# A change to a kernel

A Trainium2 kernel in raw Bass. Each change is traced through the code before it is run; then its result is given, and at the end why.

## The inputs

From the reference program:

~~~python
D_MODEL = 1024
BATCH = 1
SEQ = 256
DEPTH = 2
D_MIX = D_MODEL
SSD_INNER = D_MIX // 2
SSD_HEAD_DIM = 64
SSD_HEADS = SSD_INNER // SSD_HEAD_DIM
SSD_GROUPS = 2
SSD_STATE = 128
SSD_CONV = 4
SSD_CHUNK = 128
SSD_XBC = SSD_INNER + 2 * SSD_GROUPS * SSD_STATE
POOL_WIDTH = D_MIX // 4
POOL_GROUPS = 4
POOL_GROUP_DIM = POOL_WIDTH // POOL_GROUPS
ATTN_WIDTH = D_MIX - SSD_INNER - POOL_WIDTH
ATTN_HEAD_DIM = 64
ATTN_HEADS = ATTN_WIDTH // ATTN_HEAD_DIM
ROPE_DIM = ATTN_HEAD_DIM // 4
ROPE_THETA = 500000.0
MOBA_BLOCK = 256
MOBA_TOPK = 3
MOBA_QCHUNK = 64
D_FF = 2816
RMS_EPS = 1e-6
OFF_Z = 0
OFF_XBC = OFF_Z + SSD_INNER
OFF_DT = OFF_XBC + SSD_XBC
OFF_POOL = OFF_DT + SSD_HEADS
OFF_Q = OFF_POOL + POOL_WIDTH
OFF_K = OFF_Q + ATTN_WIDTH
OFF_V = OFF_K + ATTN_WIDTH
IN_COLS = OFF_V + ATTN_WIDTH
GRID_W = 64
CTX_LEN = 256
HEAD_DIM = 64
N_HEADS_A = 8
N_KV_A = 2
N_HEADS_B = 8
N_KV_B = 2
G_A = N_HEADS_A // N_KV_A
G_B = N_HEADS_B // N_KV_B
QA = N_HEADS_A * HEAD_DIM
def setup_inputs(seed=0):
    out = dict(first_inputs(seed))
    for name, value in second_inputs(seed + 1).items():
        if name != "x":
            out[name + "_2"] = value
    return out
def setup_inputs(seed=0):
    import zlib
    import numpy as np
    out = dict(_drawn_inputs(seed))
    spreads = {}
    factors = {'conv_b': 4.274,
     'ctx_2': 6.201,
     'ada_b_2': 4.182,
     'norm1_g_2': 3.318,
     'norm2_g_2': 3.616,
     'qnorm_a_2': 8.0,
     'knorm_a_2': 8.0,
     'qnorm_b_2': 8.0,
     'knorm_b_2': 8.0,
     'sink_b_2': 8.0}
    for name, (base, spread) in spreads.items():
        noise = np.random.default_rng([zlib.crc32(name.encode()), seed]).standard_normal(out[name].shape)
        drawn = base * np.exp(spread * noise) if base else spread * noise
        out[name] = jnp.asarray(drawn.astype(out[name].dtype))
    for name, factor in factors.items():
        out[name] = (out[name] * factor).astype(out[name].dtype)
    return out
~~~

## The kernel

This version passes the check below. Parts that the changes do not touch are left out, as marked.

~~~python
from contextlib import ExitStack, contextmanager
import numpy as np
import concourse.bass as bass
from concourse import mybir
F32 = mybir.dt.float32
F32R = mybir.dt.float32r
ACT = mybir.ActivationFunctionType
ALU = mybir.AluOpType
AX = mybir.AxisListType.X
P = 128
S = 256
NT = S // P
D = 1024
# ... lines 14 to 18 left out
FC = 256
FB = FC // P
N1 = F1 // FC
NX = FE // FC
NM = NE * NX
GC = 512
PIECE = 2048
EPS = 1e-6
# ... lines 27 to 32 left out
TALL = NE - len(CAPS)
MID = TALL - 1
NWIDE = MID
SLOTS = sum(CAPS)
OFFS = tuple(sum(CAPS[:i]) for i in range(len(CAPS)))
LAST = NE - 1
# ... lines 39 to 109 left out
    def loop(self, engine, label, turns, start=0):
        before = dict(self.count)
# ... lines 112 to 119 left out
def moe_order():
    kinds = "MM" + "NM" * 11 + "M" + "NNN" + "N" + "NNNW" * 13 + "NNW" + "LLW" + "LW" * 11 + "LWW"
    of = {"W": iter([(r, j) for r in range(NWIDE) for j in range(NX)]), "M": iter([(MID, j) for j in range(NX)]),
# ... lines 123 to 140 left out
HOME = [n % 3 if n < FIRST else (n - FIRST + 3) % RAWS for n in range(len(PIECES))]
# ... lines 142 to 147 left out
def build(nc, T, out, mods, kept):
    ctx = ExitStack()
    with ctx:
        def sb(name, shape, dt=F32):
            return ctx.enter_context(nc.sbuf_tensor(name, shape, dt))
# ... lines 153 to 158 left out
        sem = Sems()
# ... lines 160 to 162 left out
        d_hi, d_lo = sb("d_hi", [P, PIECE], F32R), sb("d_lo", [P, PIECE], F32R)
        x_hi, x_lo = sb("x_hi", [P, KD, S], F32R), sb("x_lo", [P, KD, S], F32R)
        ht_hi, ht_lo = sb("ht_hi", [P, FB, S], F32R), sb("ht_lo", [P, FB, S], F32R)
        res = sb("res", [P, NT, D])
        xn = sb("xn", [P, NT, D])
        gbc = sb("gbc", [P, D])
        gcol = sb("gcol", [P, 4, KD])
# ... lines 170 to 175 stand in the diff
        warm = sb("warm", [P, 4])
        ARENA = 9504
        shared_at = -(-nc.sbuf_base // 32) * 32
        arena = sb("arena", [P, ARENA])
        mod = sb("mod", [P, KD, S])
        cmask = sb("cmask", [P, 2 * P])
        qmask = sb("qmask", [P, 3 * P])
# ... lines 183 to 186 left out
        def over(name, at, shape, dt=F32):
# ... lines 188 to 202 left out
        psum = ctx.enter_context(nc.psum_tensor("psum", [P, 8, 512], F32))
        Y = psum[:, 0:4, :].rearrange("p (t h) n -> p t (h n)", t=NT)
# ... lines 205 to 216 left out
        w2_hi = over("w2_hi", 0, [P, PIECE], F32R)
        w2_lo = over("w2_lo", 4 * PIECE, [P, PIECE], F32R)
        ht2_hi = over("ht2_hi", 4 * 7168, [P, FB, S], F32R)
        ht2_lo = over("ht2_lo", 4 * (7168 + FB * S), [P, FB, S], F32R)
# ... lines 221 to 258 left out
        qsq, ksq = area(6144, NT * 1024), area(8192, 1024)
# ... lines 260 to 267 left out
        rms = small[:, 160:208]
        ctx_rms = rms[:, 32:40]
# ... lines 270 to 284 left out
        before, count_to = rpart(0, P), rpart(P, P)
# ... lines 286 to 301 left out
        BH = P // 2
# ... lines 303 to 331 left out
        def _(sp):
            seen = Seen()
            def piece(j, src, dst, free=None):
                free = free or f"split{j}"
                sp.wait_ge(sem[free], seen(free))
                sp.sem_inc(sem["past_wait"], 1)
                sp.dma_start(dst, src).then_inc(sem[f"raw{j}"], 16)
# ... lines 339 to 350 left out
            def ffn(label, wg, wu, wd, after, ada=None, loaded=False, halved=False):
                if halved:
                    for j in range(2):
                        sp.wait_ge(sem[f"split{j}"], seen(f"split{j}"))
                        for i, w in enumerate((wg, wu)):
                            sp.dma_start(raw[:, j, i * D:(i + 1) * D].rearrange("p (k n) -> p k n", n=FC),
                                         kview(w)[:, 4 * j:4 * j + 4, 0:FC]).then_inc(sem[f"raw{j}"], 16)
                    gate_up(wg, wu, FC)
                elif not loaded:
                    gate_up(wg, wu, 0)
                    gate_up(wg, wu, FC)
                if ada is None:
                    with seen.loop(sp, label, N1 - 2) as i:
                        gate_up(wg, wu, i * FC + 2 * FC)
                        down(wd, i * FC)
# ... lines 366 to 372 stand in the diff
                            sp.wait_ge(sem[f"ada_acc{q}"], seen(f"ada_acc{q}"))
                            sp.sem_inc(sem["past_wait"], 1)
                            sp.dma_start(adaw[:, q], kview(ada[0])[:, :, bass.ds(i * 2 * AC + (ada[1] * 8 + q) * AC, AC)]
                                         ).then_inc(sem[f"ada_in{q}"], 16)
                            gate_up(wg, wu, i * 2 * FC + (2 + q) * FC)
                            down(wd, i * 2 * FC + q * FC)
                    gate_up(wg, wu, (N1 - 1) * FC)
                    down(wd, (N1 - 3) * FC)
                sp.dma_start(xn[:].rearrange("p t n -> p (t n)").rearrange("p (b n) -> p b n", n=D),
                             wd[(N1 - 1) * FC:N1 * FC, :].rearrange("(b p) n -> p b n", p=P)).then_inc(sem["last_in"], 16)
                after[0]()
                down(wd, (N1 - 2) * FC)
                seen("split2")
                after[1]()
            def layer(l):
                W = {k: T[k][l] for k in ("ff1_w_gate", "ff1_w_up", "ff1_w_down", "w_in", "w_out",
                                          "ff2_w_gate", "ff2_w_up", "ff2_w_down")}
                ffn("sp_ff1", W["ff1_w_gate"], W["ff1_w_up"], W["ff1_w_down"],
                    [lambda: plain(W["w_in"], *IN_UNITS[0]), lambda: plain(W["w_in"], *IN_UNITS[1])],
                    ada=(T["ada_w_2"][l], 0, 1), loaded=l > 0, halved=l == 0)
# ... lines 393 to 402 left out
                if l + 1 < DEPTH:
                    first = [lambda: gate_up(T["ff1_w_gate"][l + 1], T["ff1_w_up"][l + 1], 0),
                             lambda: gate_up(T["ff1_w_gate"][l + 1], T["ff1_w_up"][l + 1], FC)]
                else:
                    first = [lambda: plain(T["attn_w_in_2"][0], 0, GC), lambda: plain(T["attn_w_in_2"][0], GC, GC)]
                ffn("sp_ff2", W["ff2_w_gate"], W["ff2_w_up"], W["ff2_w_down"], first, ada=(T["ada_w_2"][l], 1, 2))
            sp.dma_start(res[:], T["x"][0].rearrange("(t p) n -> p t n", p=P)).then_inc(sem["x_in"], 16)
# ... lines 410 to 432 left out
            for n, (what, c) in enumerate(PIECES):
# ... lines 434 to 440 left out
                to, arrived = raws[HOME[n]], sem[f"m_raw{HOME[n]}"]
# ... lines 442 to 459 left out
        def _(pool):
            seen = Seen()
            seen.count["ada_row"] = 2
            M = mods
            def bc(row, n=P):
                return row.unsqueeze(0).broadcast_to([n, row.shape[0]])
            def load(dst, src, name="consts"):
                pool.dma_start(dst, src, allow_slow_non_contiguous=True).then_inc(sem[name], 16)
# ... lines 468 to 472 left out
            nc.gpsimd.memset(epsc[:, 0:1], EPS).then_inc(sem["pool_zero"], 1)
            nc.gpsimd.memset(epsc[:, 1:2], 4 * EPS).then_inc(sem["pool_zero"], 1)
# ... lines 475 to 499 left out
            def link(ins):
                ins.then_inc(sem["pool_step"], 1)
                pool.wait_ge(sem["pool_step"], seen("pool_step"))
# ... lines 503 to 505 left out
            def columns(cols):
                gains_in()
# ... lines 508 to 514 stand in the diff
                W = T["pool_w"][l]
                pool.wait_ge(sem["uq_out"], seen("uq_out"))
# ... lines 517 to 519 left out
                src, dst = a, b
                link(nc.gpsimd.tensor_copy(um[:], a[:, :, PAD:n]))
                for g in range(4):
# ... lines 523 to 529 left out
                    src, dst = dst, src
                nc.gpsimd.tensor_tensor(um[:], pm[:], um[:], ALU.subtract).then_inc(sem["pooled"], 1)
            def mixer_loads(l):
                for dst, src in [(convw, T["conv_w"][l].rearrange("j (c p) -> p j c", p=P)),
# ... lines 534 to 538 left out
                    pool.dma_start(dst, src, allow_slow_non_contiguous=True).then_inc(sem["mix_par"], 16)
            for l in range(DEPTH):
# ... lines 541 to 549 left out
                for c in range(2):
                    pool.dma_start(crow[c], T["ada_b_2"][0][bass.ds(l * D + c * GC, GC)].unsqueeze(0)).then_inc(sem["ctx_bias"], 16)
# ... lines 552 to 556 left out
                for c in range(2):
                    pool.wait_ge(sem["ctx_row"], seen("ctx_row", 2))
                    pool.sem_inc(sem["past_wait"], 1)
                    pool.dma_start(M[0, 0, bass.ds(l * D + c * GC, GC)].unsqueeze(0), crow[c]).then_inc(sem["ctx_stored"], 16)
# ... lines 561 to 596 left out
        def _(pe):
# ... lines 598 to 600 left out
            pe.sem_inc(sem["d_done"], 1)
            par = [0]
            def mm3(o, xh, xl, wh, wl, start, last):
                pe.matmul(o, xh, wh, start=start, stop=False, skip_group_check=True)
                pe.matmul(o, xh, wl, start=False, stop=False, skip_group_check=True)
                return pe.matmul(o, xl, wh, start=False, stop=last, skip_group_check=True)
# ... lines 607 to 621 left out
            def plain_tok(outs, n, c0=0, w=None, last=True, rows=False):
                w = w or n
                wh, wl = wview(n)
                for t in range(NT):
# ... lines 626 to 630 left out
                    if rows and t == 0:
                        ins.then_inc(sem["y0"], 1)
# ... lines 633 to 635 left out
            def plain_tr(outs, n, last=True):
                wh, wl = wview(n)
# ... lines 638 to 650 left out
            def gate_up():
                split_in()
                b = par[0]
                for t in range(NT):
                    for k in range(KD):
                        x_in(k)
                        wh, wl = (w[:, b, :, k * FC:(k + 1) * FC] for w in (a_hi, a_lo))
                        ins = mm3(psum[:, 4 + t, :].rearrange("p (a n) -> p a n", n=FC),
                                  x_hi[:, k, t * P:(t + 1) * P], x_lo[:, k, t * P:(t + 1) * P],
# ... lines 660 to 671 stand in the diff
                pe.wait_ge(sem["ht"], seen("ht"))
                for t in range(NT):
                    ins = down_tile(t, d_hi, d_lo, ht_hi, ht_lo, first, False)
                ins.then_inc(sem["d_done"], 1)
            def last_downs():
# ... lines 677 to 684 left out
                down_tile(0, d_hi, d_lo, ht_hi, ht_lo, False, False)
                pe.wait_ge(sem["ht"], seen("ht"))
# ... lines 687 to 695 stand in the diff
                    for t in range(NT):
                        for k in range(4 * half, 4 * half + 4):
                            if t == 0:
                                x_in(k)
                            wh, wl = (w[:, 0, :, k * FC:(k + 1) * FC] for w in (a_hi, a_lo))
                            ins = mm3(psum[:, 4 + t, :].rearrange("p (a n) -> p a n", n=FC),
# ... lines 702 to 718 left out
            def ffn(label, n, ada=False, halved=False):
                if halved:
                    first_gate_up()
                else:
                    gate_up()
                turn_hidden()
                gate_up(); down(True)
                if ada:
                    column_sum(0)
                turn_hidden()
                with seen.loop(pe, label, (n - 3) // 2 - ada):
                    for q in range(2):
                        gate_up(); down(False)
                        if ada:
                            column_sum(1 - q)
                        turn_hidden()
                if ada:
                    gate_up(); down(False); column_sum(1); turn_hidden()
                    gate_up(); down(False); turn_hidden()
                for _ in range((n - 3) % 2):
                    gate_up(); down(False); turn_hidden()
                gate_up()
                last_downs()
# ... lines 742 to 768 left out
            def moe_gather():
# ... lines 770 to 772 left out
                for r in range(TALL, NE):
                    i = r - TALL
                    _, at = tall(r)
                    for t in range(NT):
                        of = twice[:, t].rearrange("p a n -> p (a n)") if r == LAST else onehot[t][:, at]
                        b, o = (6 + i // 2, (i % 2) * S) if i < 4 else (3, 0)
                        ins = pe.transpose(psum[0:summed(r), b, o + t * P:o + (t + 1) * P], of, ident[:])
                for r in range(TALL, NE):
                    rows, at = tall(r)
# ... lines 782 to 907 left out
            def to_x(busy=0, after=5, step=1):
                keep_busy(TB, busy)
                for t in range(NT):
                    pe.wait_ge(sem["xn_ready"], seen("xn_ready"))
                    for k in range(KD):
                        if t and k == KD // 2:
                            pe.wait_ge(sem["xn_ready"], seen("xn_ready"))
                        ins = pe.transpose(psum[:, k // 2, (k % 2) * S + t * P:(k % 2) * S + (t + 1) * P],
                                           xn[:, t, k * P:(k + 1) * P], ident[:])
                        if t and k % 2:
                            ins.then_inc(sem["xt_psum"], 1)
                keep_busy(TB, after)
                fresh[0] = step
            def event(name):
                pe.wait_ge(sem[name], seen(name))
# ... lines 923 to 1137 left out
        def _(act):
# ... lines 1139 to 1141 left out
            def go(*a, **k):
                return nc.scalar.activation(*a, **k)
            def link(ins):
                ins.then_inc(sem["act_step"], 1)
                act.wait_ge(sem["act_step"], seen("act_step"))
            def event(name):
                act.wait_ge(sem[name], seen(name))
            def unit():
                act.wait_ge(sem["a_done"], seen("a_done"))
            def unit_skip():
                seen("a_done")
            def split_piece(j, n=PIECE):
                if j == 0:
                    act.wait_ge(sem["a_done"], seen("a_free"))
                act.wait_ge(sem[f"raw{j}"], seen(f"raw{j}", 16))
                go(a_hi[:, par[0], j, 0:n], raw[:, j, 0:n], ACT.Copy).then_inc(sem["hi"], 1)
                par[0] ^= j
# ... lines 1159 to 1161 left out
            def split_half(j):
# ... lines 1163 to 1165 left out
                go(a_hi[:, 0, :, j * D:(j + 1) * D], raw[:, j, :].rearrange("p (i n) -> p i n", n=D), ACT.Copy).then_inc(sem["hi"], 1)
                par[0] ^= j
            def split_d():
                act.wait_ge(sem["d_done"], seen("d_free"))
                act.wait_ge(sem["raw2"], seen("raw2", 16))
                go(d_hi[:], raw[:, 2, :], ACT.Copy).then_inc(sem["hi"], 1)
            def hidden_hi():
                event("t_psum")
                go(ht_hi[:].rearrange("p b s -> p (b s)"), TB, ACT.Copy).then_inc(sem["ht_hi"], 1)
            def period(u, ahead, last=False):
# ... lines 1176 to 1180 left out
                go(sg[:, 0, :], psum[:, 4, 0:FC], ACT.Silu).then_inc(sem["sg0"], 1)
                if u:
                    split_d()
                if last:
                    seen("d_free")
                    act.wait_ge(sem["last_in"], seen("last_in", 16))
                    go(w2_hi[:], xn[:].rearrange("p t n -> p (t n)"), ACT.Copy).then_inc(sem["hi"], 1)
                unit()
                go(sg[:, 1, :], psum[:, 5, 0:FC], ACT.Silu).then_inc(sem["sg1"], 1)
            def ffn(label, n, nxt, split=False):
                period(0, None if split else PIECE)
                with seen.loop(act, label, (n - 2) // 2):
                    for _ in range(2):
                        period(1, PIECE)
                if n % 2:
                    period(1, PIECE)
                period(1, nxt, True)
                table(ACT.Sqrt)
                for t in range(NT):
                    at = slice(t * P, (t + 1) * P)
                    event("t_psum")
                    go(ht2_hi[:, :, at], TB.rearrange("p (b s) -> p b s", s=S)[:, :, at], ACT.Copy).then_inc(sem["ht_hi"], 1)
                    if t == 0:
                        split_piece(0)
            def table(func):
                c = 1 + (ACT.Sqrt, ACT.Silu, ACT.Exp).index(func)
                go(warm[:, c:c + 1], warm[:, 0:1], func)
            def root(t, width, double):
# ... lines 1209 to 1236 stand in the diff
                event("scale")
                for k in range(KD):
                    if k % 2 == 0:
                        event("xt_psum")
                    both = dict(bias=gcol[:, 1, k:k + 1], scale=gcol[:, 3, k:k + 1])
                    ins = go(x_hi[:, k, :], psum[:, k // 2, (k % 2) * S:(k % 2) * S + S], ACT.Identity, **both)
                    if shifted and k % 2:
                        ins = go(mod[:, k, :], psum[:, k // 2, (k % 2) * S:(k % 2) * S + S], ACT.Identity, **both)
                    ins.then_inc(sem["x_hi"], 1)
            def mixer():
# ... lines 1247 to 1286 left out
                go(zs, psum[:, 0:2, :], ACT.Silu).then_inc(sem["z_out"], 1)
# ... lines 1288 to 1299 left out
                go(xn[:, :, 512:768], MB.rearrange("p (t n) -> p t n", t=NT), ACT.Copy).then_inc(sem["pool_out"], 1)
# ... lines 1301 to 1305 left out
                for t in range(NT):
                    ins = go(xsd[:, t, :], xdt[:, t, :], ACT.Square, accum_out=st[:, 0, t:t + 1])
                link(ins)
                for t in range(NT):
                    root(t, SSD_IN, False)
                to_x(False)
                split_a()
# ... lines 1313 to 1320 stand in the diff
                    split_half(1)
# ... lines 1322 to 1338 stand in the diff
            for t in range(NT):
                for v in range(2):
# ... lines 1341 to 1344 left out
            go(qsq3[:, :, 0:512], qq[:, :, 0:512], ACT.Square).then_inc(sem["q_out"], 1)
# ... lines 1346 to 1353 left out
            unit()
            to_x()
            split_a(4 * 256)
            for t in range(NT):
                go(q5[:, t, 1, 1], heads(psum[:, 4 + t, 0:256]), ACT.Copy)
            go(vk[:, 2:4, P:2 * P], psum[:, 4:6, 384:512], ACT.Copy)
# ... lines 1360 to 1366 stand in the diff
                ins = go(kk[:, 0:2, y * P:(y + 1) * P], psum[:, b:b + 2, 0:P], ACT.Copy)
# ... lines 1368 to 1374 stand in the diff
            blocks = psum[:, 0:4, :].rearrange("p b (h s) -> p (b h) s", s=S)
            go(x_hi[:, 0:4, :], blocks[:, 0:4], ACT.Copy).then_inc(sem["qk_hi2"], 1)
# ... lines 1377 to 1379 left out
            def exps(p):
                act.wait_ge(sem["amax2"], p + 1)
                h = heads_of(p)
                for v in range(2):
                    n = 2 * p + v
                    go(prob2[p % 2][:, v, :], psum[:, 2 * (p % 2) + v, :], ACT.Exp, scale=rms[:, h][:, v:v + 1], bias=sm2[:, 1, n:n + 1],
                       accum_out=sm2[:, 2, n:n + 1]).then_inc(sem["probs2"], 1)
# ... lines 1387 to 1397 left out
            def values_out(n, half=None):
                k, q, at = out_of(n, half)
                act.wait_ge(sem["pv2_psum"], 2 * n + (1 if half == 0 else 2))
                go(out_t[64:P, k, q], psum[64:P, 5 if half else 7, at].rearrange("p (g q) -> p g q", q=P), ACT.Copy).then_inc(sem["out_v1"], 1)
            def out_hi(k, done):
                act.wait_ge(sem["out_v1"], done)
                act.wait_ge(sem["out_v0"], done)
# ... lines 1405 to 1416 left out
            table(ACT.Sqrt)
            for half in range(2):
                values_out(3, half)
                out_hi(4 + 2 * half, 4 + half)
# ... lines 1421 to 1429 stand in the diff
                unit()
                go(cg, psum[:, 4 + 2 * half:6 + 2 * half, :].rearrange("p b (h s) -> p (b h) s", s=S), ACT.Copy).then_inc(sem["cg"], 1)
                split_a(); unit()
                split_a(); unit()
# ... lines 1434 to 1438 left out
            split_a()
# ... lines 1440 to 1446 stand in the diff
            table(ACT.Silu)
            def hi(n):
                what, c = PIECES[n]
                act.wait_ge(sem[f"m_raw{HOME[n]}"], RAW_AT[n])
                if what < 2:
                    if c > 1:
                        act.wait_ge(sem["m_half"], HALVES[c - 1])
                    to = a_hi[:, c % 2, what, :]
                else:
# ... lines 1456 to 1459 left out
                    to = down_hi[c % 2][:]
                of = raws[HOME[n]]
                if n < 2:
                    to, of = a_hi[:, 0, :, n * D:(n + 1) * D], of.rearrange("p (i n) -> p i n", n=D)
                go(to, of, ACT.Copy).then_inc(sem["m_hi"], 1)
            def gathered2(pair):
                act.wait_ge(sem["m_xg"], pair + 1)
                for k in (2 * pair, 2 * pair + 1):
                    of = psum[:, k // 2, (k % 2) * S:(k % 2) * S + P + BH]
# ... lines 1469 to 1471 left out
            def gathered(k):
                act.wait_ge(sem["m_xg"], KD // 2 + k + 1)
                bank = k % 3
                go(xg_hi[:, k, :], psum[:, bank, 0:PLAIN], ACT.Identity, bias=gcol[:, 1, k:k + 1],
                   scale=gcol[:, 3, k:k + 1])
                go(x_both[:, k, 0:P // 2], psum[:, bank, PLAIN:SLOTS], ACT.Identity, bias=gcol[:, 1, k:k + 1],
                   scale=gcol[:, 3, k:k + 1]).then_inc(sem["m_xg_hi"], 1)
# ... lines 1479 to 1509 left out
            def moe_hidden_hi(c):
                r, j = ORDER[c]
                act.wait_ge(sem["m_turned"], c + 1)
                of = psum[:, banks_of(c)[0], :]
# ... lines 1514 to 1552 left out
        def _(dve):
# ... lines 1554 to 1563 left out
            def mark():
                marks.append(marks.pop(0))
                return marks[-1]
            def link(ins):
                ins.then_inc(sem["dve_step"], 1)
                dve.wait_ge(sem["dve_step"], seen("dve_step"))
            def event(name, n=1):
                dve.wait_ge(sem[name], seen(name, n))
            def unit():
                dve.wait_ge(sem["a_done"], seen("a_done"))
            def unit_skip(n=1):
                seen("a_done", n)
            def split_piece(j, n=PIECE):
                event("hi")
                V.tensor_tensor(a_lo[:, par[0], j, 0:n], raw[:, j, 0:n], f(a_hi[:, par[0], j, 0:n]),
                                ALU.subtract).then_inc(sem[f"split{j}"], 1)
                par[0] ^= j
# ... lines 1581 to 1591 left out
            def hidden_lo():
# ... lines 1593 to 1595 left out
            def hidden(t, scale):
# ... lines 1597 to 1600 left out
                else:
                    V.scalar_tensor_tensor(hb[:, t, :], sg[:, t, :], scale(t), up, ALU.mult, ALU.mult).then_inc(sem[f"h{t}"], 1)
            def period(u, ahead, scale=None, ada=None, last=False):
# ... lines 1604 to 1610 left out
                if last:
                    event("hi")
                    V.tensor_tensor(w2_lo[:], xn[:].rearrange("p t n -> p (t n)"), f(w2_hi[:]), ALU.subtract).then_inc(sem["split2"], 1)
                if ada is not None:
# ... lines 1615 to 1623 left out
                    ins.then_inc(sem[f"ada_acc{ada}"], 1)
                hidden(1, scale)
                if ada is not None:
                    event("ada_sum")
                    event(f"ada_bias{ada}", 16)
                    V.tensor_tensor(adar[:, ada, :], MB[:, 0:AQ], adar[:, ada, :], ALU.add).then_inc(sem["ada_row"], 1)
            def ffn(label, n, nxt, scale=None, ada=False, split=False):
                s = scale or (lambda u: None)
                period(0, None if split else PIECE, s(0))
                with seen.loop(dve, label, (n - 2) // 2) as i:
                    for q in range(2):
                        period(1, PIECE, s(i * 2 + (1 + q)), q if ada else None)
                if n % 2:
                    period(1, PIECE, s(n - 2))
                period(1, nxt, s(n - 1), last=True)
                for t in range(NT):
                    at = slice(t * P, (t + 1) * P)
                    event("ht_hi")
                    V.tensor_tensor(ht2_lo[:, :, at], TB.rearrange("p (b s) -> p b s", s=S)[:, :, at], f(ht2_hi[:, :, at]),
                                    ALU.subtract).then_inc(sem["ht"], 1)
# ... lines 1644 to 1651 stand in the diff
                        V.tensor_scalar(xn[:, t, c], src(t)[:, c], st[:, 1, t:t + 1], None, ALU.mult).then_inc(sem["xn_ready"], 1)
            def to_x(n_gain=1, extra=None):
                event("gain", 16 * n_gain)
                if extra:
                    event(extra)
                V.scalar_tensor_tensor(gcol[:, 3, :], gcol[:, 2, :], 1.0, gcol[:, 0, :], ALU.add, ALU.mult).then_inc(sem["scale"], 1)
                for pair in range(KD // 2):
                    event("x_hi", 2)
                    for k in (2 * pair, 2 * pair + 1):
                        of = psum[:, k // 2, (k % 2) * S:(k % 2) * S + S]
                        if n_gain < 3:
                            V.scalar_tensor_tensor(x_lo[:, k, :], of, gcol[:, 3, k:k + 1], f(x_hi[:, k, :]),
                                                   ALU.mult, ALU.subtract).then_inc(sem["x_lo"], 1)
                            continue
# ... lines 1666 to 1699 stand in the diff
                a, b = dts[:, 0:S], dts[:, S:2 * S]
                link(V.tensor_scalar(a, MB[0:8, 0:S], dtb, 0.0, ALU.add, ALU.max))
                link(V.tensor_tensor(a, a, dts[:, 2 * S:3 * S], ALU.add))
                link(V.tensor_scalar(dts[:, 2 * S:3 * S], a, dts[:, 3 * S:3 * S + 1], -1.0, ALU.mult, ALU.mult))
                link(V.memset(dts[:, 3 * S:4 * S], 1.0))
                V.tensor_tensor_scan(b, dts[:, 3 * S:4 * S], dts[:, 2 * S:3 * S], 0.0, ALU.mult, ALU.add).then_inc(sem["acs_rows"], 1)
                split_a(4 * GC)
                link(V.memset(xT[:, :, 0:CPAD], 0.0))
                event("bc_out")
                def taps(name, c0):
                    for j in range(4):
                        for c in range(c0, c0 + 4):
                            src = xT[:, c, j:j + S]
# ... lines 1713 to 1733 left out
                def context_add(c, bank):
                    event("ctx_sum")
                    V.tensor_tensor(crow[c], bank[0:1, :], crow[c], ALU.add).then_inc(sem["ctx_row"], 1)
# ... lines 1737 to 1764 left out
                scale = 64.0 ** -0.5
# ... lines 1766 to 1807 left out
                for t in range(NT):
                    ins = V.tensor_tensor(xn[:, t, 768:D].rearrange("p (h d) -> p h d", d=64),
# ... lines 1810 to 1812 left out
                V.tensor_copy(mark(), epsc[:, 0:1]).then_inc(sem["xn_ready"], 3)
                to_x(2, "gain_one")
                context_row(1, psum[:, 4, :])
# ... lines 1816 to 1828 stand in the diff
                    split_half(1)
# ... lines 1830 to 1842 stand in the diff
            def gained(t, y):
                x = kk[:, t, y * P:(y + 1) * P].rearrange("p (h d) -> p h d", d=64)
                return V.tensor_tensor(x, x, qkg[:, 2 + y:3 + y, :].broadcast_to(list(x.shape)), ALU.mult)
            tmp = mod[:].rearrange("p k s -> p (k s)").rearrange("p (i h d) -> p i h d", i=4, d=32)
            def turned(x, t, nh):
# ... lines 1848 to 1853 left out
                return V.tensor_tensor(x[:, :, :, 1], tmp[:, 2, 0:nh], tmp[:, 3, 0:nh], ALU.add)
            def turned_q(y):
# ... lines 1856 to 1862 stand in the diff
            V.tensor_scalar(nsink, nsink, -1.0, None, ALU.mult)
            V.tensor_copy(band_r[:], band[:])
# ... lines 1865 to 1867 left out
            to_x(3)
            split_a(4 * 256)
            unit_skip(5)
# ... lines 1871 to 1877 stand in the diff
            V.tensor_scalar(rms[:, 0:32], rms[:, 0:32], 64.0 ** -0.5, None, ALU.mult)
            for t in range(NT):
# ... lines 1880 to 1882 left out
            for t in range(NT):
                link(turned(kk[:, 2 + t, :], t, 4))
# ... lines 1885 to 1891 stand in the diff
            for t in range(NT):
# ... lines 1893 to 1914 left out
            def normed(p):
# ... lines 1916 to 1925 left out
            def values_out(n, half=None):
                k, q, at = out_of(n, half)
                dve.wait_ge(sem["pv2_psum"], 2 * n + (1 if half == 0 else 2))
                V.tensor_copy(out_t[0:64, k, q], psum[0:64, 4 if half else 6, at].rearrange("p (g q) -> p g q", q=P)).then_inc(sem["out_v0"], 1)
# ... lines 1930 to 1933 left out
            for p in range(PAIRS):
# ... lines 1935 to 1937 left out
                if p in (2, 4, 7, 9):
                    split_piece(int(p in (4, 9)))
# ... lines 1940 to 1943 left out
            values_out(3, 0)
# ... lines 1945 to 1956 stand in the diff
            def blocks4(b):
                return psum[:, b:b + 2, :].rearrange("p b (h s) -> p (b h) s", s=S)
            for half in range(2):
                if half:
                    split_a()
                unit()
                event("cg")
                if half == 0:
                    V.tensor_copy(mark(), epsc[:, 0:1]).then_inc(sem["conv_free"], 1)
# ... lines 1966 to 1969 left out
                if half == 0:
                    V.tensor_copy(mark(), epsc[:, 0:1]).then_inc(sem["conv_free"], 1)
                    V.tensor_copy(mark(), epsc[:, 0:1]).then_inc(sem["cg_used"], 1)
# ... lines 1973 to 1981 left out
                unit()
# ... lines 1983 to 1985 left out
            for k in range(KD):
# ... lines 1987 to 1996 stand in the diff
            V.tensor_copy(lg_rows, TB[0:NE, 0:S]).then_inc(sem["m_rows"], 1)
# ... lines 1998 to 2001 left out
            def first_max(src, dst, col):
# ... lines 2003 to 2013 left out
            V.tensor_tensor(picked, f1, f2, ALU.add).then_inc(sem["m_picked"], 1)
# ... lines 2015 to 2025 left out
            def piece_lo(n):
# ... lines 2027 to 2029 left out
                of = raws[HOME[n]]
                if n < 2:
                    h, o = (w[:, 0, :, n * D:(n + 1) * D] for w in (a_hi, a_lo))
                    of = of.rearrange("p (i n) -> p i n", n=D)
                V.tensor_tensor(o, of, f(h), ALU.subtract).then_inc(sem["m_split"], 1)
# ... lines 2035 to 2056 left out
            for t in range(NT):
                for r in range(TALL, NE):
                    rows, at = tall(r)
# ... lines 2060 to 2199 left out
def kernel(**inputs):
# ... lines 2201 to 2209 left out
    T = {}
    for name, a in arrays.items():
        T[name] = nc.dram_tensor(f"in_{name}", a.shape, F32, kind="ExternalInput").ap()
# ... lines 2213 to 2218 left out
~~~

## The check

Each version is built for the chip and then run in the instruction-level simulator with its race detector on. The run must end, and the outputs must be finite and agree with the reference within bounds. A version can fail by a data race, a semaphore race, a deadlock, NaN or inf, wrong values, a read of memory that it has not written, or a refusal by the build. The simulator fills memory that was never written with NaN and refuses most reads of bytes that still belong to an earlier tile. The race detector takes semaphore waits and drains, with what follows from them, as order. Queue order serves between TensorE's matmuls and transposes, except in the row-tile case below; on another engine it does not order a compute instruction's write after an earlier compute instruction's read, whatever the distance. It also counts as data races, when nothing orders them, two engines on one PSUM bank and 32-partition quadrant, reads included; two matmuls from different row tiles of one tiling mode into one bank and quadrant; and two Pool instructions in which different Q7 cores both read or both write the same 16 partitions, the cores being counted from each operand's start partition. A wait on an engine's compute instruction covers its earlier compute instructions. Most reads of SBUF or PSUM bytes last written under another tensor's name are refused, padding included.

## Change 1, to the kernel above

~~~diff
--- before.py
+++ after.py
@@ -170,6 +170,7 @@
         sg = sb("sg", [P, NT, FC])
         hb = sb("hb", [P, NT, FC])
         st = sb("st", [P, 2, NT])
+        sums = sb("sums", [P, 2, NT, 2])
         ident = sb("ident", [P, P])
         epsc = sb("epsc", [P, 2])
         small = sb("small", [P, 256])
@@ -366,7 +367,7 @@
                 else:
                     if ada[1]:
                         sp.wait_ge(sem["ctx_stored"], seen("ctx_stored", 32))
-                    sp.wait_ge(sem["res_ready"], seen("res_ready", ada[2] * NT))
+                    sp.wait_ge(sem["res_ready"], seen("res_ready", ada[2] * 2 * NT))
                     sp.sem_inc(sem["past_wait"], 1)
                     with seen.loop(sp, label, 4) as i:
                         for q in range(2):
@@ -508,7 +509,7 @@
                 for n, (i, src) in enumerate(cols):
                     pool.dma_start(gcol[:, i, 0:src.shape[1]], src, allow_slow_non_contiguous=True).then_inc(sem["gain"], 16)
             def row(src):
-                pool.wait_ge(sem["res_ready"], seen("res_ready", NT))
+                pool.wait_ge(sem["res_ready"], seen("res_ready", 2 * NT))
                 pool.sem_inc(sem["past_wait"], 1)
                 pool.dma_start(gbc[:], bc(src)).then_inc(sem["gain_row"], 16)
             def pool_branch(l):
@@ -660,12 +661,15 @@
                                   wh, wl, k == 0, k == KD - 1)
                     ins.then_inc(sem["a_done"] if t else sem["gu0"], 1)
                 par[0] ^= 1
+            def down_half(t, h, weights_hi, weights_lo, hidden_hi, hidden_lo, first, last):
+                for b in range(FB):
+                    wh, wl = (w[:, b * D + h * 512:b * D + h * 512 + 512] for w in (weights_hi, weights_lo))
+                    ins = mm3(psum[:, 2 * t + h, :], hidden_hi[:, b, t * P:(t + 1) * P],
+                              hidden_lo[:, b, t * P:(t + 1) * P], wh, wl, first and b == 0, last and b == FB - 1)
+                return ins
             def down_tile(t, weights_hi, weights_lo, hidden_hi, hidden_lo, first, last):
                 for h in range(2):
-                    for b in range(FB):
-                        wh, wl = (w[:, b * D + h * 512:b * D + h * 512 + 512] for w in (weights_hi, weights_lo))
-                        ins = mm3(psum[:, 2 * t + h, :], hidden_hi[:, b, t * P:(t + 1) * P],
-                                  hidden_lo[:, b, t * P:(t + 1) * P], wh, wl, first and b == 0, last and b == FB - 1)
+                    ins = down_half(t, h, weights_hi, weights_lo, hidden_hi, hidden_lo, first, last)
                 return ins
             def down(first):
                 pe.wait_ge(sem["split2"], seen("split2"))
@@ -687,9 +691,11 @@
                 turn(1)
                 pe.wait_ge(sem["split2"], seen("split2"))
                 down_tile(0, w2_hi, w2_lo, ht2_hi, ht2_lo, False, True).then_inc(sem["y0"], 1)
-                down_tile(1, d_hi, d_lo, ht_hi, ht_lo, False, False).then_inc(sem["d_done"], 1)
+                down_half(1, 0, d_hi, d_lo, ht_hi, ht_lo, False, False)
                 pe.wait_ge(sem["ht"], seen("ht"))
-                down_tile(1, w2_hi, w2_lo, ht2_hi, ht2_lo, False, True).then_inc(sem["d_done"], 1)
+                down_half(1, 0, w2_hi, w2_lo, ht2_hi, ht2_lo, False, True).then_inc(sem["y0"], 1)
+                down_half(1, 1, d_hi, d_lo, ht_hi, ht_lo, False, False).then_inc(sem["d_done"], 1)
+                down_half(1, 1, w2_hi, w2_lo, ht2_hi, ht2_lo, False, True).then_inc(sem["d_done"], 1)
             def first_gate_up():
                 for half in range(2):
                     pe.wait_ge(sem[f"split{half}"], seen(f"split{half}"))
@@ -1209,28 +1215,50 @@
                 go(st[:, 1, t:t + 1], st[:, 0, t:t + 1], ACT.Sqrt, scale=(4.0 if double else 1.0) / width,
                    bias=epsc[:, 1:2] if double else epsc[:, 0:1]).then_inc(sem["root"], 1)
             squared = mod[:].rearrange("p k s -> p (k s)")[:, 0:D]
-            def norm_rows(src, wait, double=False, to=lambda t: xn[:, t, :], done="act_step", piece=False):
-                for t in range(NT):
+            def pre_norm(src=lambda t: res[:, t, :], wait=lambda t: event("res_ready"), tiles=range(NT)):
+                for t in tiles:
                     wait(t)
-                    go(to(t), src(t), ACT.Square, accum_out=st[:, 0, t:t + 1]).then_inc(sem[done], 1)
-                    act.wait_ge(sem[done], seen(done))
-                    root(t, D, double)
-                    if piece and t == 0:
-                        split_piece(1)
-            def pre_norm(src=lambda t: res[:, t, :], wait=lambda t: event("res_ready")):
-                norm_rows(src, wait)
-            def post_norm(wait, double=False, piece=False):
-                norm_rows(lambda t: Y[:, t, :], wait, double, lambda t: squared, "y_squared", piece)
-            def rows_done(t):
-                if t == 0:
+                    go(xn[:, t, :], src(t), ACT.Square, accum_out=st[:, 0, t:t + 1]).then_inc(sem["act_step"], 1)
+                    act.wait_ge(sem["act_step"], seen("act_step"))
+                    root(t, D, False)
+            def squares(src, of, t, h, mean_of, done):
+                at = slice(h * GC, (h + 1) * GC)
+                go(squared[:, at], src[:, at], ACT.Square, scale=mean_of ** -0.5, accum_out=sums[:, of, t, h:h + 1]).then_inc(sem[done], 1)
+            def sums_root(of, t, done):
+                act.wait_ge(sem[done], seen(done, 2))
+                event("sum_ready")
+                go(st[:, 1, t:t + 1], sums[:, of, t, 1:2], ACT.Sqrt, bias=sums[:, of, t, 0:1]).then_inc(sem["root"], 1)
+            def passage(wait, mean_of=None, piece=False):
+                for t in range(NT):
+                    if mean_of:
+                        for h in range(2):
+                            wait(t, h)
+                            squares(Y[:, t, :], 1, t, h, mean_of, "squared")
+                        sums_root(1, t, "squared")
+                    if t == 0:
+                        if piece:
+                            split_piece(1)
+                        event("res_ready")
+                        pre_norm(tiles=(0,))
+                    else:
+                        for h in range(2):
+                            event("res_ready")
+                            squares(res[:, 1, :], 0, 1, h, D, "squared")
+                        sums_root(0, 1, "squared")
+            def rows_done(t, h):
+                if t == 0 and h == 0:
+                    unit()
+                elif t == 0:
                     event("y0")
-                else:
+                elif h:
                     unit()
             def ffn_done(n):
-                def wait(t):
-                    if t == 0:
+                def wait(t, h):
+                    if t == 0 and h == 0:
                         event("y0")
-                    else:
+                    elif t and h == 0:
+                        event("y0")
+                    elif t:
                         act.wait_ge(sem["d_done"], seen("y_done", n))
                 return wait
             def to_x(shifted=True):
@@ -1313,8 +1341,9 @@
             act.wait_ge(sem["pool_zero"], 8)
             table(ACT.Sqrt)
             for l in range(DEPTH):
-                pre_norm()
                 if l == 0:
+                    event("res_ready"); event("res_ready")
+                    pre_norm()
                     split_half(0)
                 to_x(False)
                 if l == 0:
@@ -1322,17 +1351,16 @@
                 act.wait_ge(sem["consts_in"], 1)
                 go(cs[:].rearrange("p k r -> p r k"), small[:, 128:144].rearrange("p (r k) -> p r k", k=KD), ACT.Silu).then_inc(sem["silu_c"], 1)
                 ffn("act_ff1", N1, 4 * 8, l > 0)
-                post_norm(ffn_done(N1), True, True)
-                pre_norm(); to_x(False); mixer()
-                unit()
+                passage(ffn_done(N1), D / 4, True)
+                to_x(False); mixer()
                 split_a()
-                post_norm(rows_done)
-                pre_norm(); to_x(False); table(ACT.Silu); ffn("act_ff2", N1, PIECE)
-                post_norm(ffn_done(N1), True, True)
+                passage(rows_done, D)
+                to_x(False); table(ACT.Silu); ffn("act_ff2", N1, PIECE)
+                passage(ffn_done(N1), D / 4, True)
             q5 = qq.rearrange("p t (y g v d) -> p t y v g d", y=2, v=2, d=64)
             def heads(ap):
                 return ap.rearrange("p (g d) -> p g d", d=64)
-            pre_norm(); to_x()
+            to_x()
             act.wait_ge(sem["ctx_in"], 16)
             pre_norm(lambda t: ctxr[:, t, :], lambda t: None)
             unit()
@@ -1360,7 +1388,7 @@
             link(go(kk[:, 2:4, P:2 * P], psum[:, 4:6, 256:384], ACT.Copy))
             go(qsq3[:, :, 512:1024], qq[:, :, 512:1024], ACT.Square).then_inc(sem["q_out"], 1)
             go(ksq[:, 512:1024], kk[:, 2:4, :].rearrange("p t n -> p (t n)"), ACT.Square).then_inc(sem["squares"], 1)
-            event("head_ssq")
+            event("sum_ready")
             go(rms, rms, ACT.Sqrt, scale=1.0 / 64, bias=epsc[:, 0:1]).then_inc(sem["head_root"], 1)
             for y, b in ((0, 6), (1, 0)):
                 unit()
@@ -1368,7 +1396,7 @@
                 go(vk[:, 0:2, y * P:(y + 1) * P], psum[:, b:b + 2, P:2 * P], ACT.Copy).then_inc(sem["heads_out"], 1)
             link(ins)
             go(ksq[:, 0:512], kk[:, 0:2, :].rearrange("p t n -> p (t n)"), ACT.Square).then_inc(sem["squares"], 1)
-            event("head_ssq")
+            event("sum_ready")
             go(ctx_rms, ctx_rms, ACT.Sqrt, scale=1.0 / 64, bias=epsc[:, 0:1]).then_inc(sem["head_root"], 1)
             table(ACT.Exp)
             event("qk2_psum")
@@ -1421,9 +1449,8 @@
             unit()
             split_a()
             unit()
-            pre_norm(); to_x(); table(ACT.Silu); ffn("act_ffn", N1, PIECE)
-            split_piece(1)
-            pre_norm(); to_x()
+            passage(None); to_x(); table(ACT.Silu); ffn("act_ffn", N1, PIECE)
+            passage(None, None, True); to_x()
             for half in range(2):
                 if half:
                     split_a()
@@ -1440,7 +1467,7 @@
             unit()
             split_a(4 * NE)
             unit()
-            pre_norm(); to_x()
+            passage(None); to_x()
             unit()
             event("top2")
             go(lg[:, 6, :, 0:1], lg[:, 6, :, 0:1], ACT.Exp).then_inc(sem["top2_exp"], 1)
@@ -1644,8 +1671,8 @@
                     if t == 0:
                         split_piece(0)
                 unit_skip(n)
-            def pre_norm(src=lambda t: res[:, t, :]):
-                for t in range(NT):
+            def pre_norm(src=lambda t: res[:, t, :], tiles=range(NT)):
+                for t in tiles:
                     event("root")
                     link(V.reciprocal(st[:, 1, t:t + 1], st[:, 1, t:t + 1]))
                     for c in (slice(0, D),) if t == 0 else (slice(0, D // 2), slice(D // 2, D)):
@@ -1666,34 +1693,54 @@
                         if k % 2 == 0:
                             link(V.tensor_scalar(mod[:, k, :], of, gcol[:, 3, k:k + 1], gcol[:, 1, k:k + 1], ALU.mult, ALU.add))
                         V.tensor_tensor(x_lo[:, k, :], mod[:, k, :], f(x_hi[:, k, :]), ALU.subtract).then_inc(sem["x_lo"], 1)
-            def rows_done(t):
-                if t == 0:
+            def rows_done(t, h):
+                if t == 0 and h == 0:
+                    unit()
+                elif t == 0:
                     event("y0")
-                else:
+                elif h:
                     unit()
             def ffn_done(n):
-                def wait(t):
-                    if t == 0:
+                def wait(t, h):
+                    if t == 0 and h == 0:
                         event("y0")
-                    else:
+                    elif t and h == 0:
+                        event("y0")
+                    elif t:
                         dve.wait_ge(sem["d_done"], seen("y_done", n))
                 return wait
-            def post_norm(wait, normed=True, piece=False):
+            def first_sum(of, t, done, eps):
+                event(done)
+                V.tensor_scalar(sums[:, of, t, 0:1], sums[:, of, t, 0:1], eps, None, ALU.add).then_inc(sem["sum_ready"], 1)
+            def passage(wait, eps=None, piece=False):
                 event("gain_row", 16)
                 for t in range(NT):
-                    if piece and t:
-                        split_piece(1)
-                    wait(t)
-                    if normed:
-                        event("y_squared")
-                    link(V.tensor_tensor(xn[:, t, :], Y[:, t, :], gbc[:], ALU.mult))
-                    if normed:
+                    for h in range(2):
+                        at = slice(h * GC, (h + 1) * GC)
+                        wait(t, h)
+                        if eps and h == 0:
+                            first_sum(1, t, "squared", eps)
+                        elif eps:
+                            event("squared")
+                        ins = V.tensor_tensor(xn[:, t, at], Y[:, t, at], gbc[:, at], ALU.mult)
+                        if not eps:
+                            link(ins)
+                            V.tensor_tensor(res[:, t, at], res[:, t, at], xn[:, t, at], ALU.add).then_inc(sem["res_ready"], 1)
+                        if t and h == 0:
+                            pre_norm(tiles=(0,))
+                    if eps:
+                        link(ins)
                         event("root")
                         link(V.reciprocal(st[:, 1, t:t + 1], st[:, 1, t:t + 1]))
-                        ins = V.scalar_tensor_tensor(res[:, t, :], xn[:, t, :], st[:, 1, t:t + 1], res[:, t, :], ALU.mult, ALU.add)
-                    else:
-                        ins = V.tensor_tensor(res[:, t, :], res[:, t, :], xn[:, t, :], ALU.add)
-                    ins.then_inc(sem["res_ready"], 1)
+                        for h in range(2):
+                            at = slice(h * GC, (h + 1) * GC)
+                            V.scalar_tensor_tensor(res[:, t, at], xn[:, t, at], st[:, 1, t:t + 1], res[:, t, at],
+                                                   ALU.mult, ALU.add).then_inc(sem["res_ready"], 1)
+                    if t == 0 and piece:
+                        split_piece(1)
+                first_sum(0, 1, "squared", EPS)
+                seen("squared")
+                pre_norm(tiles=(1,))
             def mixer():
                 event("mix_par", 16 * 9)
                 event("soft")
@@ -1816,13 +1863,13 @@
                 split_a()
                 context_add(1, psum[:, 4, :])
             dve.wait_ge(sem["x_in"], 16)
-            V.tensor_copy(mark(), res[:, 0, 0:1]).then_inc(sem["res_ready"], NT)
+            V.tensor_copy(mark(), res[:, 0, 0:1]).then_inc(sem["res_ready"], 2 * NT)
             dve.wait_ge(sem["pool_zero"], 8)
             dve.wait_ge(sem["ident_in"], 16)
             V.reduce_sum(four, ident[:, 0:P:P // 4], AX)
             for l in range(DEPTH):
-                pre_norm()
                 if l == 0:
+                    pre_norm()
                     split_half(0)
                 to_x()
                 if l == 0:
@@ -1830,13 +1877,12 @@
                 dve.wait_ge(sem["consts_in"], 1)
                 event("silu_c")
                 ffn("dve_ff1", N1, 4 * 8, ada=True, split=l > 0)
-                post_norm(ffn_done(N1), piece=True)
-                pre_norm(); to_x(); mixer()
-                unit_skip()
+                passage(ffn_done(N1), 4 * EPS, True)
+                to_x(); mixer()
                 split_a()
-                post_norm(rows_done)
-                pre_norm(); to_x(); ffn("dve_ff2", N1, PIECE, ada=True)
-                post_norm(ffn_done(N1), piece=True)
+                passage(rows_done, EPS)
+                to_x(); ffn("dve_ff2", N1, PIECE, ada=True)
+                passage(ffn_done(N1), 4 * EPS, True)
             def scaled(x, n, c):
                 x = x.rearrange("p t (h d) -> p (t h) d", d=64)
                 return V.tensor_tensor(x, x, rms[:, c:c + n].unsqueeze(2).broadcast_to([P, n, 64]), ALU.mult)
@@ -1856,7 +1902,7 @@
                 event("q_gained")
                 for t in range(NT):
                     link(turned(qq[:, t, y * 512:(y + 1) * 512], t, 8))
-            pre_norm(); to_x(3)
+            to_x(3)
             pre_norm(lambda t: ctxr[:, t, :])
             event("att_in", 16 * 10)
             split_a()
@@ -1871,7 +1917,7 @@
             link(V.memset(rms[:, 32:40], 1.0))
             event("squares")
             V.reduce_sum(rms[:, 0:32], qsq.rearrange("p (h d) -> p h d", d=64), AX)
-            V.reduce_sum(rms[:, 40:48], ksq[:, 512:1024].rearrange("p (h d) -> p h d", d=64), AX).then_inc(sem["head_ssq"], 1)
+            V.reduce_sum(rms[:, 40:48], ksq[:, 512:1024].rearrange("p (h d) -> p h d", d=64), AX).then_inc(sem["sum_ready"], 1)
             event("head_root")
             link(V.reciprocal(rms, rms))
             link(scaled(kk[:, 2:4, :], 8, 40))
@@ -1885,7 +1931,7 @@
             turned_q(1)
             V.tensor_copy(mark(), epsc[:, 0:1]).then_inc(sem["roped2"], 1)
             event("squares")
-            V.reduce_sum(ctx_rms, ksq[:, 0:512].rearrange("p (h d) -> p h d", d=64), AX).then_inc(sem["head_ssq"], 1)
+            V.reduce_sum(ctx_rms, ksq[:, 0:512].rearrange("p (h d) -> p h d", d=64), AX).then_inc(sem["sum_ready"], 1)
             event("head_root")
             link(V.reciprocal(ctx_rms, ctx_rms))
             link(scaled(kk[:, 0:2, :], 8, 32))
@@ -1945,12 +1991,11 @@
             out_lo(4)
             values_out(3, 1)
             out_lo(6)
-            unit_skip()
             split_a()
-            post_norm(rows_done, False)
-            pre_norm(); to_x(3); ffn("dve_ffn", N1, PIECE)
-            post_norm(ffn_done(N1), False, True)
-            pre_norm(); to_x(3)
+            passage(rows_done)
+            to_x(3); ffn("dve_ffn", N1, PIECE)
+            passage(ffn_done(N1), None, True)
+            to_x(3)
             V.memset(zT[:, :, 0:1], 0.0)
             V.memset(zT[:, :, S + 1:S + 2], 0.0)
             banks = ((4, 2, 0), (6, 4, 2))
@@ -1987,10 +2032,9 @@
                 event("x_hi")
                 V.tensor_tensor(x_lo[:, k, :], mod[:, k, :], f(x_hi[:, k, :]), ALU.subtract).then_inc(sem["x_lo"], 1)
             split_a()
-            unit_skip()
             split_a(4 * NE)
-            post_norm(rows_done, False)
-            pre_norm(); to_x(3)
+            passage(rows_done)
+            to_x(3)
             unit()
             L, e1, c1, f1, L2, f2, m, _ = (lg[:, i] for i in range(8))
             g8 = by_expert[:, NT:2 * NT, :]
~~~

### Trace

1. Hunks in order.
 - New tensor `sums` [P,2,NT,2]: 32 bytes per partition.
 - SP and Pool `res_ready` steps doubled.
 - PE: `down_half` split out. `last_downs` now finishes bank 2, increments `y0`, then finishes bank 3.
 - ACT: `passage` replaces `post_norm` plus `pre_norm`; `squares` and `sums_root` use `squared` and `sum_ready`.
 - ACT: `rows_done` and `ffn_done` wait per half; the calls are rewritten.
 - ACT and DVE: `head_ssq` is renamed `sum_ready`.
 - DVE: `passage`, `first_sum`, a per-tile `pre_norm`, an initial `res_ready` of 4; `unit_skip` calls are removed.

2. `res_ready`. DVE starts it at `2 * NT` = 4. ACT takes two events plus two in `pre_norm` = 4. Each passage adds 4 and ACT takes 4 (two for tile 0, two for tile 1). SP waits for 4 in ff1 of layer 0 and 12 in its ff2. Layer 1 ff1 waits for 16 = 4 + 3·4. Pool's `row` steps by 4, and every read of `gbc` in a passage precedes its fourth increment. The counts agree. Users in left-out lines cannot be seen.

3. `last_downs`. Bank 2 (t=1, h=0) gets its d part, then the `ht` wait, its w2 part and `y0`. Bank 3 gets its d part with `d_done`, then its w2 part with `d_done`. `d_done` still rises by two. The first increment follows the last read of `d_hi`/`d_lo`, so the "free" meaning holds. `y0` rises by 2, and `ffn_done` takes it at (0,0) and (1,0). Nothing is lost there.

4. `rows_done`. The old order was one unit skipped, then `y0`, then a unit. The new one is a unit at (0,0), `y0` at (0,1) and a unit at (1,1), with the separate `unit`/`unit_skip` dropped. In the attention and conv parts ACT keeps its own two `unit()` calls. Totals match on both engines.

5. `squared` and `sum_ready` with `eps`. ACT increments `squared` 2+2+2. DVE takes 1+1, 1+1, then one in `first_sum` and one by `seen`. DVE increments `sum_ready` for (1,0), (1,1) and (0,1), and ACT waits for it three times. Can they deadlock? ACT's `squares` for (1,1) needs `res_ready` of tile 0, which DVE issues before its wait for that square. `root` goes (1,0), pre-norm 0, (1,1), (0,1) on ACT, and DVE waits in that order. No cycle.

6. Arithmetic. `scale=mean_of ** -0.5` inside Square gives x²/mean. With `D / 4` and `4 * EPS` this is the old factor 4 and bias. Tile 1 of the pre-norm uses `D` and `EPS`. ACT adds the first half's sum as bias. The values agree. The [P,1] bias and scalar operands are legal.

7. Bytes of `sums`, `st`, `mod` and `xn`. Can ACT's next square overwrite `sums` while its own root reads it? `root` goes to DVE and returns through `res_ready` or through `xn_ready` and `xt_psum`, so it is ordered. DVE's second write of `xn[:, 1]` follows `event("root")`, which follows both `res_ready` increments of the tile. In the attention passages ACT's write to `squared` (the front of `mod`) follows a `res_ready`, which covers DVE's earlier reads of `mod`. These hold on the printed lines.

8. Banks shared by ACT and DVE. Y tile t half h is bank 2t+h. DVE reads a bank only after `event("squared")` for that half, when ACT has finished with it. That pair is ordered.

9. Banks shared with TensorE: what does the early pre-norm of tile 0 release? In DVE's `passage`, at t=1 and h=0, `if t and h == 0: pre_norm(tiles=(0,))` runs. Its single slice writes `xn[:, 0, 0:1024]` with `.then_inc(sem["xn_ready"], 1)`. Only afterwards does the loop reach h=1, with `wait(1,1)`, `event("squared")` and the read of `Y[:, 1, 512:1024]`, which is bank 3.

10. PE's `to_x` is printed whole. For t=0 it does `pe.wait_ge(sem["xn_ready"], seen("xn_ready"))` once, then eight transposes into `psum[:, k // 2, (k % 2) * S + t * P:...]`. Those are banks 0,0,1,1,2,2,3,3. For k=6 and k=7 they write bank 3, columns 0..127 and 256..383, on all four quadrants. PE's only further `xn_ready` waits are at t=1.

11. Does anything hold PE back from bank 3? `xn_ready` covers DVE instructions issued before it: the reads of banks 0, 1 and 2. It does not cover the bank 3 read, issued later. On ACT the root that DVE waited for follows only tile 0's squares. ACT's bank 3 square comes after that, so nothing orders it before PE either. PE's queue order puts the transposes after its own `down_half(1, 1, ...)`, so bank 3 holds its finished sum when the transposes reach it. `keep_busy` takes `TB` and adds no wait for these readers in the printed code. In the old code both tiles of Y had been read before the first `xn_ready`.

12. Timing at the first passage, layer 0 after ff1. PE has been released and its transposes follow `d_done`, which is also what ACT and DVE wait for before reading bank 3. ACT's Square of bank 3, DVE's multiply and PE's transposes therefore have no order. The Trainium skill's PSUM page says that a TensorE write beside another engine's read of the same bank and quadrant is a collision error with wrong data. Besides the collision, the transposes replace 256 columns of Y tile 1 before they are read.

13. Other passages. With `rows_done`, (1,1) waits for the last unit, and PE again goes from that unit to `to_x` on the early `xn_ready`. Without `eps`, DVE's bank 3 multiply also comes after pre-norm 0. The same gap recurs. The calls of PE's `to_x` are left out, but the diff adds no PE wait to them.

14. Weighing. Counts, arithmetic and SBUF order hold. The unordered access is on bank 3, between PE's tile 0 transposes and the reads of Y[1, 512:] by ACT and DVE, met at the first passage on any schedule since no wait links them. Wrong values would follow from the same overwrite, but the race detector should report the access itself first. The forecast is a data race.

Verdict before the run: it fails with a data race (chance of passing: 4 in 100).

### Result

The version failed with a data race.

~~~text
PsumBankConflict: PSUM bank conflict (core 0): PE WRITE(psum) and the earlier Activation READ(psum) both use PSUM bank 3, partitions 0-31, and nothing orders them: the earlier instruction is Activation instruction #93 and engine PE is only synchronized with Activation instructions through #92.
Prior Instruction I-15488 : ACT Activation wait:S[d_done]>=12 out=[dt.float32@mod_set+512:[[2048, 128], [1, 512]], dt.float32@sums_set+7:[[8, 128], [1, 1]]] in=[dt.float32@psum_set+1536:[[4096, 128], [1, 512]], 0, 0.0625, 0] func=ActivationFunctionType.Square  update:S[squared]++1
Current Instruction I-3462 :  PE Matmult out=[dt.float32@psum_set+1536:[[4096, 128], [1, 128]]] in=[dt.float32@ident_set:[[128, 128], [1, 128]], dt.float32@xn_set+768:[[2048, 128], [1, 128]]] start_tensor_calc=True stop_tensor_calc=True is_transpose=True tile_size=(128, 128) tile_position=(0, 0) 
~~~

## Trying a fix

Steps 9 to 12 found this. Activation #93 is ACT's Square of `Y[:, 1, 512:1024]` (`psum_set+1536`, bank 3); the PE Matmult reading `xn_set+768` is tile 0's k=6 transpose. The early `xn_ready` covers Activation only through #92, so both tile 0 transposes into bank 3 must wait longer.

~~~diff
--- before.py
+++ after.py
@@ -914,7 +914,8 @@
             def to_x(busy=0, after=5, step=1):
                 keep_busy(TB, busy)
-                for t in range(NT):
+                tiles = [(t, k) for t in range(NT) for k in range(KD)]
+                for turns in (tiles[:KD - 2], tiles[KD - 2:]):
                     pe.wait_ge(sem["xn_ready"], seen("xn_ready"))
-                    for k in range(KD):
+                    for t, k in turns:
                         if t and k == KD // 2:
                             pe.wait_ge(sem["xn_ready"], seen("xn_ready"))
~~~

Tile 0's k=6 and k=7 now follow the second `xn_ready`, which DVE raises after its own bank 3 read and after the `squared` wait that covers ACT's. The first `xn_ready` already covers banks 0 to 2. PE still takes three `xn_ready` steps, and each `xt_psum` follows both tiles' transposes of its bank. DVE needs nothing from the two moved transposes to reach that increment, so no cycle appears. The remaining risk is a second fault in left-out lines, such as a `res_ready` or `a_done` count. Chance of passing: 82 in 100.

The patched version passed the check.

The pass confirms the new order for all passages in the simulator; the patched version was not run on a chip. The patch cures the fault and keeps the early release for banks 0 to 2, giving up only the early start of k=6 and k=7. The forecast's "`squared` wait" exists only with `eps`; without it ACT reads no Y. By the printed lines, moving DVE's tile 0 pre-norm behind its h=1 read would also order the pair, but it would hold back all eight transposes.

## Why change 1 failed

The rule is stated by the check and by the Trainium skill's PSUM page: a TensorE write and another engine's read in one bank and quadrant must be ordered. Before the change, `post_norm` finished both tiles of Y before `pre_norm` raised the first `xn_ready`, so one wait covered every bank. On a chip an overlap raises a collision error with wrong data. Even without overlap in time, early transposes can overwrite 256 columns of Y. No chip run shows this.

The trace in hindsight. The forecast was right. Steps 9 to 11 decided it.

Step 8 is false as worded: "DVE reads a bank only after `event("squared")`" holds only when `eps` is set. Without it DVE has no such wait, and no ACT square reads Y because `mean_of` is None.

Step 4's "one unit skipped" holds for DVE only: before `split_a()` at the end of the mixer, the old ACT code waited with `unit()`.

Step 12 is false where it says that ACT's Square, DVE's multiply and PE's transposes have no order. With `eps`, as in this passage, DVE's multiply follows ACT's Square through `event("squared")`; only PE's transposes are unordered against the two. Step 12 also states the overwrite before the reads as certain. The missing order only allows it, and the message calls the Activation read the earlier instruction.

The failing run settles the ACT–PE pair on bank 3. The DVE–PE pair and the recurrence in step 13 are not named by its message, but follow from the printed lines; step 13 rests partly on PE's left-out `to_x` calls. Step 2 left other `res_ready` users unseen. The patched version passed with those counts untouched, so the first fault hid no second one that the check finds.

To carry over. When a change lets one engine start while others still access PSUM, list every bank and quadrant that the released engine accesses. Check that its waits, with what follows from them, order it against the other engines' accesses to each.
